# A change to a kernel

A Trainium2 kernel in raw Bass. Each change is traced through the code before it is run; then its result is given, and at the end why.

## The inputs

From the reference program:

~~~python
D_MODEL = 1024
BATCH = 1
SEQ = 256
DEPTH = 2
HEAD_DIM = 64
N_HEADS_SB = 8
N_HEADS_MOBA = 8
W_SB = N_HEADS_SB * HEAD_DIM
W_MOBA = N_HEADS_MOBA * HEAD_DIM
N_BRANCH = 2
IN_COLS = 3 * W_SB + 3 * W_MOBA + N_BRANCH * D_MODEL
SB_Q_BLOCK = 128
MOBA_BLOCK = 256
MOBA_TOPK = 3
MOBA_Q_CHUNK = 16
REL_BUCKETS = 32
REL_MAX_DIST = 128
D_FF = 3584
N_EXPERTS = 8
TOP_K = 2
D_FF_EXPERT = 3584
N_DENSE = (DEPTH + 1) // 2
N_MOE = DEPTH // 2
N_MOD = 6
EPS = 1e-6
NEG_INF = -1e30
kernel_name = 'hybrid_stickbreak_moba_moe_block'
_drawn_inputs = setup_inputs
def setup_inputs(seed: int = 0) -> dict:
    key = jax.random.key(seed)
    ks = jax.random.split(key, 20)
    f32 = jnp.float32
    def w(k, shape, fan_in, mult=1.0):
        return jax.random.normal(k, shape, f32) * (mult * fan_in ** -0.5)
    def gain(k, shape):
        return 1.0 + 0.05 * jax.random.normal(k, shape, f32)
    return {
        'x': jax.random.normal(ks[0], (BATCH, SEQ, D_MODEL), f32),
        'c': jax.random.normal(ks[1], (BATCH, D_MODEL), f32),
        'w_mod': w(ks[2], (DEPTH, D_MODEL, N_MOD * D_MODEL), D_MODEL, 0.5),
        'b_mod': 0.01 * jax.random.normal(ks[3], (DEPTH, N_MOD * D_MODEL), f32),
        'g_mix_pre': gain(ks[4], (DEPTH, D_MODEL)),
        'g_mix_post': gain(ks[5], (DEPTH, D_MODEL)),
        'g_ffn_pre': gain(ks[6], (DEPTH, D_MODEL)),
        'g_ffn_post': gain(ks[7], (DEPTH, D_MODEL)),
        'w_in': w(ks[8], (DEPTH, D_MODEL, IN_COLS), D_MODEL),
        'w_proj_sb': w(ks[9], (DEPTH, W_SB, D_MODEL), W_SB),
        'w_proj_moba': w(ks[10], (DEPTH, W_MOBA, D_MODEL), W_MOBA),
        'w_out': w(ks[11], (DEPTH, D_MODEL, D_MODEL), D_MODEL),
        'rel_bias': 0.5 * jax.random.normal(ks[12], (REL_BUCKETS, N_HEADS_MOBA), f32),
        'w1_dense': w(ks[13], (N_DENSE, D_MODEL, D_FF), D_MODEL),
        'w3_dense': w(ks[14], (N_DENSE, D_MODEL, D_FF), D_MODEL),
        'w2_dense': w(ks[15], (N_DENSE, D_FF, D_MODEL), D_FF),
        'w_router': w(ks[16], (N_MOE, D_MODEL, N_EXPERTS), D_MODEL),
        'w1_moe': w(ks[17], (N_MOE, N_EXPERTS, D_MODEL, D_FF_EXPERT), D_MODEL),
        'w3_moe': w(ks[18], (N_MOE, N_EXPERTS, D_MODEL, D_FF_EXPERT), D_MODEL),
        'w2_moe': w(ks[19], (N_MOE, N_EXPERTS, D_FF_EXPERT, D_MODEL), D_FF_EXPERT),
    }
def setup_inputs(seed=0):
    import zlib
    import numpy as np
    out = dict(_drawn_inputs(seed))
    spreads = {}
    factors = {}
    for name, (base, spread) in spreads.items():
        noise = np.random.default_rng([zlib.crc32(name.encode()), seed]).standard_normal(out[name].shape)
        drawn = base * np.exp(spread * noise) if base else spread * noise
        out[name] = __import__('jax').numpy.asarray(drawn.astype(out[name].dtype))
    for name, factor in factors.items():
        out[name] = (out[name] * factor).astype(out[name].dtype)
    return out
~~~

## The kernel

This version passes the check below. Parts that the changes do not touch are left out, as marked.

~~~python
from contextlib import ExitStack
import concourse.bass as bass
from concourse import mybir
F32 = mybir.dt.float32
F32R = mybir.dt.float32r
I32 = mybir.dt.int32
ALU = mybir.AluOpType
ACT = mybir.ActivationFunctionType
AX = mybir.AxisListType.X
P = 128
D = 1024
KC = D // P
S = 256
C = S // P
# ... lines 15 to 17 left out
NB = 512
# ... lines 19 to 21 left out
E = 8
# ... lines 23 to 41 left out
FFN_BASE = [0, 2 * FBLK]
# ... lines 43 to 58 left out
RING = _ring()
RING_POS = {entry: pos for pos, entry in enumerate(RING)}
MODS_AFTER = {s: [] for s in range(MOE0)}
# ... lines 62 to 68 stand in the diff
            return ctx.enter_context(nc.sbuf_tensor(name, shape, dt))
        def sem(name):
            return ctx.enter_context(nc.semaphore(name))
# ... lines 72 to 74 left out
        condb = sb("condb", [P, D])
        x = sb("x", [P, C, D])
        hhi = sb("hhi", [P, KC, S], F32R)
        hlo = sb("hlo", [P, KC, S], F32R)
        ohi = sb("ohi", [P, KC, S], F32R)
        olo = sb("olo", [P, KC, S], F32R)
        wide = sb("wide", [P, 2 * C * D])
        gates = wide[:].rearrange("p (c n) -> p c n", c=C)
        xn = wide[:, 0:C * D].rearrange("p (c n) -> p c n", c=C)
        yacc = wide[:, C * D:2 * C * D].rearrange("p (c n) -> p c n", c=C)
        vals = sb("vals", [P, 2, C, NB])
        h32 = vals[:].rearrange("p b c n -> p (b c n)").rearrange("p (k t) -> p k t", k=KC)
# ... lines 87 to 93 left out
        hid = qk[:, 0:C * NB].rearrange("p (c n) -> p c n", c=C)
# ... lines 95 to 103 left out
        ident = sb("ident", [P, P])
# ... lines 105 to 112 left out
        wr = sb("wr", [P, KC, E])
        ss = sb("ss", [P, 8])
# ... lines 115 to 128 left out
        rowsB = qk[0:64, 2176:2176 + P]
# ... lines 130 to 132 left out
        ps = ctx.enter_context(nc.psum_tensor("ps", [P, 8, NB], F32))
        bank = [ps[:, i, :] for i in range(8)]
# ... lines 135 to 137 left out
        hi_done = sem("hi_done")
        lo_done = sem("lo_done")
# ... lines 140 to 145 stand in the diff
        small_in = sem("small_in")
        x_in = sem("x_in")
        rel_in = sem("rel_in")
        wr_in = sem("wr_in")
# ... lines 150 to 161 left out
        sq_done = sem("sq_done")
        rstd_done = sem("rstd_done")
# ... lines 164 to 182 left out
        at_done = sem("at_done")
# ... lines 184 to 192 left out
        gps_done = sem("gps_done")
        gate_sb = sem("gate_sb")
# ... lines 195 to 201 left out
        gl_done = sem("gl_done")
# ... lines 203 to 233 left out
        def wait_at_least(eng, semaphore, value):
            if not isinstance(value, int) or value > 0:
                eng.wait_ge(semaphore, value)
        def split_hi(act, s, r=0):
            act.wait_ge(raw_full[slot(s)], dma_value(s, r))
            wait_at_least(act, unit_used, number(s, r) - SPLIT + 1)
            nc.scalar.activation(whi[:, s % SPLIT, :], raw[:, slot(s), :], ACT.Copy).then_inc(hi_done, 1)
# ... lines 241 to 245 left out
        def mod_columns(dve, i):
            pos = RING_POS[("mod", i)]
            dve.wait_ge(raw_full[pos % RAW], 16 * (pos // RAW + 1))
            for n, m in enumerate(MOD_COLUMNS[i]):
                tile = raw[:, pos % RAW, n * D:(n + 1) * D]
                nc.vector.scalar_tensor_tensor(tile, tile, 1.0, condb[:], ALU.mult, ALU.mult,
                                               accum_out=modT[:, m:m + 1]).then_inc(mod_done, 1)
        def stream_lo(dve, s):
            split_lo(dve, s)
            for i in MODS_AFTER[s]:
                mod_columns(dve, i)
# ... lines 257 to 268 left out
        @block.sync
        def _(sp):
# ... lines 271 to 276 stand in the diff
                    was, m = RING[pos - RAW]
                    if was == "unit":
                        sp.wait_ge(lo_done, m + 1)
                    else:
                        sp.wait_ge(mod_done, 2 * m + 2)
                src = pre_units[n] if kind == "unit" else mod_units[n]
                sp.dma_start(raw[:, pos % RAW, :], src).then_inc(raw_full[pos % RAW], 16)
# ... lines 284 to 289 stand in the diff
                        .then_inc(bias_in, 16)
            def load_expert(e, item):
                for j in range(4):
                    load(MOE0 + j, item * FBLK, moe_units[e * FFN_UNITS + j])
                with sp.Fori(0, FBLK - 1) as t:
# ... lines 295 to 298 left out
            with sp.Fori(0, E) as e:
                load_expert(e, e)
            sp.wait_ge(ctl_done, 1)
            over = sp.value_load(ctli[0:1, 1:2], min_val=0, max_val=EXTRA)
            with sp.If(over > 0):
                with sp.Fori(0, over) as i:
# ... lines 305 to 307 left out
            for j in range(LEAD):
                load(MOE0 + j, items * FBLK, pre_units[j])
            for j in range(LEAD):
                sp.wait_ge(raw_full[slot(MOE0 + j)], dma_value(MOE0 + j, items * FBLK))
            for c in range(C):
                sp.wait_ge(x_done, 4 * 3 + 2 * (c + 1))
                sp.dma_start(out_d[0, c * P:(c + 1) * P, :], x[:, c, :]).then_inc(x_out, 16)
            sp.wait_ge(x_out, 32)
        @block.scalar
        def _(act):
            def squares_of_x(q):
                for c in range(C):
                    if q:
                        act.wait_ge(x_done, 4 * (q - 1) + 2 * c + 2)
# ... lines 322 to 338 stand in the diff
                        split_hi(act, k)
# ... lines 340 to 351 stand in the diff
                        nc.scalar.activation(h32[:, k, c * P:(c + 1) * P], bank[2 * c][:, k * P:(k + 1) * P],
                                             ACT.Identity, scale=A[:, k:k + 1],
                                             bias=modT[:, SH[q] + k:SH[q] + k + 1]).then_inc(h32a, 1)
                if q < 3:
                    act.wait_ge(h32a, KC * q)
                    nc.scalar.activation(hhi[:, 0:4, :], h32[:, 0:4, :], ACT.Copy).then_inc(hhi_done, 1)
                    act.wait_ge(h32b, KC * q)
                    nc.scalar.activation(hhi[:, 4:8, :], h32[:, 4:8, :], ACT.Copy).then_inc(hhi_done, 1)
            def mixer(l):
# ... lines 361 to 379 left out
                def after_scores(p):
# ... lines 381 to 390 left out
                    for s in range(2):
                        nmo = 8 * l + 2 * (p - 4) + s
                        act.wait_ge(mo_max, 2 * (nmo + 1))
                        nc.scalar.activation(eb[:, s, 0:S], eb[:, s, 0:S], ACT.Exp, bias=nmx[:, 2 * s:2 * s + 1],
                                             accum_out=rs[:, 2 * s:2 * s + 1]).then_inc(mo_exp, 1)
                        nc.scalar.activation(eb[:, s, S:384], eb[:, s, S:384], ACT.Exp,
                                             bias=nmx[:, 2 * s + 1:2 * s + 2],
                                             accum_out=rs[:, 2 * s + 1:2 * s + 2]).then_inc(mo_exp, 1)
                def after_arg(p):
                    for s in range(2):
# ... lines 401 to 405 left out
                        else:
                            nc.scalar.activation(at2[:, p % 2, s, :], z, ACT.Copy).then_inc(at_done, 1)
# ... lines 408 to 446 left out
            def out_squares(q):
                act.wait_ge(rstd_done, C * (q + 1))
                if q % 2 == 0:
                    for i in range(4):
# ... lines 451 to 453 left out
                        act.wait_ge(at_done, 16 * (q // 2 + 1))
# ... lines 455 to 457 left out
                        nc.scalar.activation(scr, bank[i][:], ACT.Square,
                                             accum_out=ss[:, 2 * c + half:2 * c + half + 1]).then_inc(ysq_done, 1)
                    return
                for c in range(C):
# ... lines 462 to 468 left out
                    nc.scalar.activation(h32[:].rearrange("p k t -> p (k t)")[:, 0:D] if q == 1 else gdiag,
                                         yacc[:, c, :], ACT.Square, accum_out=ss[:, c:c + 1]).then_inc(ysq_done, 1)
            squares = [0]
            items4 = [0]
            def ffn_silu(n, t, units):
                for c in range(n):
                    act.wait_ge(unit_used, units)
                    wait_at_least(act, g_done, t * n + base_of[n])
# ... lines 477 to 497 stand in the diff
            norm(1)
            for j in range(4):
                split_hi(act, FFN0 + j + LEAD)
# ... lines 501 to 504 left out
            def block_steps(n, s0, r, t, half):
                for j in range(6):
                    if j == 5:
                        ffn_ghi(n, t, 0, half)
                    split_hi(act, s0 + j + LEAD, r)
# ... lines 510 to 524 left out
            def expert_tokens(item, half):
                wait_at_least(act, elo_done, item)
                act.wait_ge(gath_done, item * 2 + (half + 1))
                for k in range(4 * half, 4 * half + 4):
                    src = bank[2 + half][:, (k % 4) * P:(k % 4 + 1) * P]
                    nc.scalar.activation(h32e[:, k, :], src, ACT.Identity, scale=A[:, k:k + 1],
                                         bias=modT[:, SH[3] + k:SH[3] + k + 1]).then_inc(h32e_done, 1)
            def expert_hi(item):
                act.wait_ge(h32e_done, item * KC + KC)
                nc.scalar.activation(hhi[:, :, 0:P], h32e[:], ACT.Copy).then_inc(ehi_done, 1)
            act.wait_ge(lg_done, 1)
            for half in range(2):
                expert_tokens(0, half)
# ... lines 538 to 543 left out
            def expert(i):
                for j in range(4):
                    split_hi(act, MOE0 + j + LEAD, i * FBLK)
                    if j == 1:
                        ffn_silu(1, i * FBLK, i * FFN_UNITS + (MOE0 + 2))
                    if j == 2:
                        act.wait_ge(cnt_sb, 1)
# ... lines 551 to 558 stand in the diff
                                    hidden_half(q + 1))
                act.wait_ge(unit_used, i * FFN_UNITS + (MOE0 + FFN_UNITS - 4))
                expert_hi(i + 1)
                for j in range(2):
                    split_hi(act, MOE0 + FFN_UNITS + j, i * FBLK)
# ... lines 564 to 579 left out
        def _(dve):
            links = [0]
            def link(ins):
                links[0] += 1
                ins.then_inc(dve_link, 1)
                dve.wait_ge(dve_link, links[0])
            def normed(q):
                for c in range(C):
                    dve.wait_ge(rstd_done, C * q + c + 1)
                    nc.vector.tensor_scalar(xn[:, c, :], x[:, c, :], rstd[:, c:c + 1], None, ALU.mult)\
# ... lines 590 to 597 stand in the diff
                    nc.vector.scalar_tensor_tensor(A[:, k:k + 1], modT[:, SC[0] + k:SC[0] + k + 1], 1.0,
# ... lines 599 to 604 stand in the diff
                    dve.wait_ge(hhi_done, k + 1)
# ... lines 606 to 611 stand in the diff
                                             colsM[:, SH[q]:SH[q] + 16], ALU.add))
                nc.vector.scalar_tensor_tensor(A[:], modT[:, SC[q]:SC[q] + KC], 1.0,
# ... lines 614 to 620 stand in the diff
                    for k in range(4, KC):
                        nc.vector.tensor_scalar(h32[:, k, c * P:(c + 1) * P],
                                                bank[2 * c + 1][:, (k - 4) * P:(k - 3) * P], A[:, k:k + 1],
                                                modT[:, SH[q] + k:SH[q] + k + 1], ALU.mult, ALU.add)\
                            .then_inc(h32b, 1)
                if q < 3:
                    for half in range(2):
                        ks = slice(4 * half, 4 * half + 4)
                        dve.wait_ge(hhi_done, HI[q] + half + 1)
                        if half:
                            dve.wait_ge(h32b, KC * q)
                        nc.vector.tensor_tensor(hlo[:, ks, :], h32[:, ks, :], hhi[:, ks, :].bitcast(F32),
# ... lines 633 to 640 left out
            def gate_take(q, half):
                dve.wait_ge(gps_done, 2 * q + half + 1)
                src = bank[7] if q == 1 else bank[GATE_BANK[q] + half]
                nc.vector.tensor_copy(gate[:, half * NB:(half + 1) * NB], src).then_inc(gate_sb, 1)
            def residual(q):
                dve.wait_ge(gate_sb, 2 * (q + 1))
                if q == 1:
                    dve.wait_ge(yadd_done, 4 * FBLK + 4)
                for i in range(4):
# ... lines 650 to 654 left out
                    nc.vector.tensor_tensor(merged[:, c, cols], src, gate[:, cols], ALU.mult).then_inc(yg_done, 1)
                dve.wait_ge(yg_done, 4 * q + 4)
                for c in range(C):
                    dve.wait_ge(ry_done, C * q + c + 1)
                    for half in range(2):
                        cols = slice(half * NB, (half + 1) * NB)
                        nc.vector.scalar_tensor_tensor(x[:, c, cols], merged[:, c, cols], rstd[:, 4 + c:5 + c],
                                                       x[:, c, cols], ALU.mult, ALU.add).then_inc(x_done, 1)
                dve.wait_ge(x_done, 4 * q + 4)
            def mixer(l):
                base = MIX1 if l else MIX0
                q = 2 * l
                def after_scores(p):
# ... lines 668 to 688 left out
                    for s in range(2):
                        if p >= 4:
# ... lines 691 to 693 left out
                            nc.vector.tensor_scalar(eb[:, s, 0:S], eb[:, s, 0:S], rs[:, 2 * s:2 * s + 1], None,
                                                    ALU.mult).then_inc(mo_p, 1)
                            nc.vector.tensor_scalar(eb[:, s, S:384], eb[:, s, S:384], rs[:, 2 * s + 1:2 * s + 2],
                                                    None, ALU.mult).then_inc(mo_p, 1)
# ... lines 698 to 750 left out
            def ffn_g(n, t, units):
                for c in range(n):
                    dve.wait_ge(unit_used, units)
                    dve.wait_ge(silu_done, t * n + (base_of[n] + c + 1))
                    wait_at_least(dve, gT_done, t * n + base_of[n])
                    nc.vector.tensor_tensor(hid[:, c, :], silu[:, c, :], bank[(2 if n == 2 else 1) + c][:], ALU.mult)\
# ... lines 757 to 763 stand in the diff
                for half in range(2):
                    if c == 1 or half == 0:
# ... lines 766 to 772 left out
            base_of = {2: FFN_BASE[0], 1: FFN_BASE[1]}
            nc.vector.memset(ones[:], 1.0).then_inc(const, 1)
# ... lines 775 to 780 stand in the diff
            dve.wait_ge(dist_ps, 1)
            nc.vector.tensor_copy(distb[:, 0:DIST], bank[5][0:HEADS, 0:DIST]).then_inc(dist_sb, 1)
# ... lines 783 to 818 left out
            lg, cand, oh1, oh2, t5, pos, comb, mem = (rt[:, i, :, :] for i in range(8))
# ... lines 820 to 872 left out
            def combine(i, c):
                dve.wait_ge(wcur_done, i + 1)
                dve.wait_ge(comb_add, i * 4 + 1)
                for half in range(2):
                    dve.wait_ge(comb_ps, i * 4 + (2 * c + half + 1))
                    cols = slice(half * NB, (half + 1) * NB)
                    nc.vector.scalar_tensor_tensor(yacc[:, c, cols], bank[2 + half][:], cur[:, 1, c:c + 1],
                                                   yacc[:, c, cols], ALU.mult, ALU.add).then_inc(comb_add, 1)
# ... lines 881 to 923 left out
        def _(pool):
            links = [0]
            def link(ins):
                links[0] += 1
                ins.then_inc(pool_link, 1)
# ... lines 929 to 932 left out
            for tile in (ident, upper, lower):
                nc.gpsimd.memset(tile[:], {"ident": 0.0, "upper": 1.0, "lower": -1.0}[tile.name]).then_inc(pool_link, 1)
# ... lines 935 to 941 left out
            select(ident[:], ALU.not_equal, -1, 1, 0, 1.0).then_inc(const, 1)
            select(upper[:], ALU.is_gt, 1, -1, 0, 0.0).then_inc(const, 1)
            select(lower[:], ALU.is_ge, -1, 1, 0, 0.0).then_inc(const, 1)
            def inv_rms(done, wait_sem, wait_val, col, parts, at_col):
                pool.wait_ge(wait_sem, wait_val)
                src = ss[:, col:col + 1]
                if parts == 2:
                    link(nc.gpsimd.tensor_tensor(src, src, ss[:, col + 1:col + 2], ALU.add))
                link(nc.gpsimd.tensor_scalar(src, src, 1.0 / D, EPS, ALU.mult, ALU.add))
                nc.gpsimd.tensor_tensor(rstd[:, at_col:at_col + 1], src, nhalf[:, 0:1], ALU.pow).then_inc(done, 1)
            def norm(q):
# ... lines 953 to 959 stand in the diff
                        pool.wait_ge(x_done, 4 * q)
                    if q % 2 == 0:
                        inv_rms(ry_done, ysq_done, count + c + 3, 2 * c, 2, 4 + c)
                    else:
                        inv_rms(ry_done, ysq_done, count + c + 1, c, 1, 4 + c)
# ... lines 965 to 967 left out
            def mixer(l):
                for a in range(5):
                    for s in range(2):
                        if a:
                            pool.wait_ge(sb_att, 8 * l + 2 * (a - 1) + s + 1)
                            keep_earlier(a - 1, s, at_done)
# ... lines 974 to 977 left out
            def extra_items():
                pos, comb = rt[:, 5, :, :], rt[:, 6, :, :]
# ... lines 980 to 1010 left out
            for i in range(4):
                nc.gpsimd.memset(wide[:, C * D + i * NB:C * D + (i + 1) * NB], 0.0).then_inc(yadd_done, 1)
# ... lines 1013 to 1042 left out
        def _(pe):
# ... lines 1044 to 1054 left out
            def transposes(q):
                for c in range(C):
# ... lines 1057 to 1059 left out
                    for half in range(2):
                        for k in range(4):
                            kk = 4 * half + k
                            ins = nc.tensor.transpose(bank[2 * c + half][:, k * P:(k + 1) * P],
                                                      xn[:, c, kk * P:(kk + 1) * P], ident[:])
                        ins.then_inc(xT_done, 1)
            def gate_rows(q):
                pe.wait_ge(gd_done, KC * (q + 1))
# ... lines 1068 to 1070 left out
            def mixer(l):
                base = MIX1 if l else MIX0
                def rows_step(s, a_hi, a_lo, kcs, banks, first, last, between=None):
                    w_hi, w_lo = unit(s, NB)
                    for c in range(C):
                        cs = slice(c * P, (c + 1) * P)
                        for k in range(4):
                            ins = three(bank[banks[c]][:], a_hi[:, kcs + k, cs], a_lo[:, kcs + k, cs], w_hi[:, k, :],
# ... lines 1079 to 1082 left out
                def first_blocks(k):
                    w_hi, w_lo = unit(base + k, NB)
                    for j in range(4):
                        if j == 2:
                            for c in range(C):
                                cs = slice(c * P, (c + 1) * P)
                                ins = three(bank[4 + c], hhi[:, k, cs], hlo[:, k, cs], w_hi[:, j, :], w_lo[:, j, :],
                                            k == 0, k == KC - 1)
                        else:
                            for cc in range(4):
                                out = bank[2 * j + cc // 2][:, (cc % 2) * S:(cc % 2 + 1) * S]
                                cols = slice(cc * P, (cc + 1) * P)
                                ins = three(out, w_hi[:, j, cols], w_lo[:, j, cols], hhi[:, k, :], hlo[:, k, :],
                                            k == 0 and cc % 2 == 0, k == KC - 1, check=False)
                        if k == KC - 1 and j < 3:
                            ins.then_inc(first_ps, 1)
                    return ins
                def scores(p):
                    for s in range(2):
                        z = bank[4 + 2 * (p % 2) + s]
                        rows = slice(s * DH, (s + 1) * DH)
# ... lines 1104 to 1111 stand in the diff
                                             skip_group_check=True).then_inc(z_done, 1)
                        else:
# ... lines 1114 to 1116 left out
                def arguments(p):
                    for s in range(2):
# ... lines 1119 to 1125 left out
                        else:
# ... lines 1127 to 1129 left out
                            nc.tensor.transpose(z[:, S:384], eb[:, s, P:S], ident[:]).then_inc(arg_done, 1)
                def weighted(p):
# ... lines 1132 to 1136 left out
                    pe.wait_ge(at_done, 16 * l + 2 * p + 2)
                    for s in range(2):
# ... lines 1139 to 1143 left out
                        ins = nc.tensor.matmul(high[rows, :], vals[:, p // 4, 1, cols], at_p[:, s, S:384], start=False,
                                               stop=True)
                    ins.then_inc(pv_done, 1)
# ... lines 1147 to 1158 left out
                for u in range(MIX_UNITS):
                    s = base + u
                    use(s)
                    if u < FIRST:
# ... lines 1163 to 1170 left out
                        if u == 0 and l:
                            pe.wait_ge(h32a, KC * 2)
                            pe.wait_ge(h32b, KC * 2)
                        first_blocks(u).then_inc(unit_used, 1)
                    elif u < 20:
# ... lines 1176 to 1180 left out
                        if j == 4:
                            w_hi, w_lo = unit(s, NB)
                            for cc in range(4):
                                out = bank[cc // 2][:, (cc % 2) * S:(cc % 2 + 1) * S]
                                cols = slice(cc * P, (cc + 1) * P)
                                for k in range(4):
                                    kk = 4 * kh + k
                                    ins = three(out, w_hi[:, k, cols], w_lo[:, k, cols], hhi[:, kk, :], hlo[:, kk, :],
# ... lines 1189 to 1191 left out
                        else:
                            b2 = 2 * (j % 2)
                            ins = rows_step(s, hhi, hlo, 4 * kh, (b2, b2 + 1), kh == 0, kh == 1, between)
                        ins.then_inc(unit_used, 1)
                    elif u < 24:
# ... lines 1197 to 1208 left out
                        rows_step(s, ohi, olo, 4 * branch, banks, True, True, between).then_inc(unit_used, 1)
# ... lines 1210 to 1219 left out
                    if u == 23:
                        for i in range(4):
                            half, c = divmod(i, 2)
                            pe.wait_ge(mg_evac, 8 * l + 4 + 2 * half + c + 1)
                            for k in range(4):
                                kk = 4 * half + k
                                ins = nc.tensor.transpose(bank[[2, 3, 6, 4][i]][:, k * P:(k + 1) * P],
                                                          merged[:, c, kk * P:(kk + 1) * P], ident[:])
                            ins.then_inc(mT_done, 1)
                    if u == 25:
                        gate_rows(2 * l)
            def up(n, s, r, kh, banks):
                use(s, r)
                w_hi, w_lo = unit(s, NB)
                for c in range(n):
                    cs = slice(c * P, (c + 1) * P)
                    for k in range(4):
                        ins = three(bank[banks + c][:], hhi[:, 4 * kh + k, cs], hlo[:, 4 * kh + k, cs], w_hi[:, k, :],
                                    w_lo[:, k, :], kh == 0 and k == 0, kh == 1 and k == 3)
# ... lines 1239 to 1247 stand in the diff
                pe.wait_ge(silu_done, t * 2 + (2 if last else 4))
                pe.wait_ge(yadd_done, t * 4 + 4)
                for part in range(2):
                    use(s + part, r)
                    w_hi, w_lo = unit(s + part, D)
                    for c in (1, 0) if part else (0, 1):
                        for half in range(2):
                            cols = slice(half * NB, (half + 1) * NB)
                            for k in range(2):
                                hk = hidden_half(b).start + 2 * part + k
                                cs = slice(c * P, (c + 1) * P)
                                ins = three(bank[(0 if c else 4) + half][:], ohi[:, hk, cs], olo[:, hk, cs],
                                            w_hi[:, k, cols], w_lo[:, k, cols], part == 0 and k == 0,
                                            part == 1 and k == 1)
                            if part and not (c == 0 and half):
                                ins.then_inc(yp_done, 1)
                            if not part and not last and (c, half) in ((0, 1), (1, 1)):
                                if c:
                                    ins.then_inc(unit_used, 1)
                                hidden_T(2, t + 1, c)
                            elif not part and c and half:
                                ins.then_inc(unit_used, 1)
                    if part:
                        ins.then_inc(unit_used, 1)
            def expert_down(s, r, part, b, last=False):
                use(s, r)
                w_hi, w_lo = unit(s, D)
                for k in range(2):
                    kk = hidden_half(b).start + 2 * part + k
                    for half in range(2):
                        cols = slice(half * NB, (half + 1) * NB)
                        ins = three(bank[4 + half][:], ohi[:, kk, 0:P], olo[:, kk, 0:P], w_hi[:, k, cols],
                                    w_lo[:, k, cols], False, last and k == 1, check=False)
# ... lines 1281 to 1287 stand in the diff
            pe.wait_ge(rel_in, 32)
            nc.tensor.matmul(bank[5][0:HEADS, 0:DIST], relx, onehot, start=True, stop=True).then_inc(dist_ps, 1)
# ... lines 1290 to 1298 left out
            for t in range(FBLK - 1):
                s0 = FFN0 + 4 + 6 * t
                for j in range(6):
# ... lines 1302 to 1304 left out
                    if j == 2:
                        pe.wait_ge(g_done, t * 2 + 2)
# ... lines 1307 to 1312 stand in the diff
                        if j:
                            pe.wait_ge(gate_sb, 3)
# ... lines 1315 to 1320 left out
            pe.wait_ge(gate_sb, 6)
            pe.wait_ge(wr_in, 16)
            for c in range(C):
                for k in range(KC):
                    pe.wait_ge(h32b if k >= 4 else h32a, KC * 2 + 4 * c + k % 4 + 1)
                    ins = nc.tensor.matmul(bank[4][:, c * E:(c + 1) * E], h32[:, k, c * P:(c + 1) * P], wr[:, k, :],
                                           start=k == 0, stop=k == KC - 1)
            ins.then_inc(lg_done, 1)
# ... lines 1329 to 1337 left out
            def gather(item, half):
                pe.wait_ge(gat_done, item * 2 + 2)
                for k in range(4):
                    kk = 4 * half + k
                    for c in range(C):
                        ins = nc.tensor.matmul(bank[2 + half][:, k * P:(k + 1) * P], xn[:, c, kk * P:(kk + 1) * P],
                                               gat[:, c, :], start=c == 0, stop=c == C - 1)
                ins.then_inc(gath_done, 1)
            def slots_T(item):
                for c in range(C):
                    ins = nc.tensor.transpose(bank[7][:, c * P:(c + 1) * P], gat[:, c, :], ident[:])
                ins.then_inc(gatT_ps, 1)
            for half in range(2):
                gather(0, half)
            pe.wait_ge(gate_sb, 8)
            def combine(i, c):
                pe.wait_ge(gatT_sb, i + 1)
                pe.wait_ge(h32e_done, i * KC + KC)
# ... lines 1356 to 1364 left out
            def expert(i):
                pe.wait_ge(elo_done, i + 1)
                for j in range(4):
                    if j == 0:
                        pe.wait_ge(silu_done, i * FBLK + base_of[1])
                    if j == 2:
                        pe.wait_ge(g_done, i * FBLK + base_of[1])
                    up(1, MOE0 + j, i * FBLK, j % 2, j // 2)
                    if j in (1, 2):
                        combine(i, j - 1)
                    if j == 2:
# ... lines 1376 to 1383 stand in the diff
                        t = i * FBLK + tt * 2 + q
                        for j in range(6):
                            if j == 0:
                                pe.wait_ge(silu_done, t + (base_of[1] + 1))
                            if j == 2:
                                pe.wait_ge(g_done, t + (base_of[1] + 1))
                            if j < 4:
                                up(1, s0 + j, i * FBLK + tt * 2, j % 2, j // 2)
                            if j == 4:
                                pe.wait_ge(gl_done, t + (base_of[1] + 1))
# ... lines 1394 to 1398 left out
                pe.wait_ge(gl_done, i * FBLK + (base_of[1] + FBLK))
# ... lines 1400 to 1436 left out
def _ffn_units(w1, w3, w2):
# ... lines 1438 to 1445 left out
    return np.stack(units)
def _layout(inputs):
    import numpy as np
    w_mod = inputs["w_mod"]
    columns = w_mod.transpose(0, 2, 1).reshape(DEPTH * MODS, P, D)
    mods = np.stack([np.concatenate([columns[m], columns[n]], axis=1) for m, n in MOD_COLUMNS])
    mixers = [_mixer_units(*(inputs[k][layer] for k in ("w_in", "w_proj_sb", "w_proj_moba", "w_out")))
              for layer in range(DEPTH)]
# ... lines 1454 to 1460 stand in the diff
    return out
def kernel(**inputs):
    import numpy as np
# ... lines 1464 to 1466 left out
    laid = _layout({k: np.asarray(v) for k, v in inputs.items()})
    arrays = {f"in_{name}": np.ascontiguousarray(a) for name, a in laid.items()}
# ... lines 1469 to 1472 left out
    out = nc.dram_tensor("out_0", (1, S, D), F32, kind="ExternalOutput").ap()
    build(nc, *args, scratch, out)
    r = run(nc, [arrays], core_ids=[0])
    return r.results[0]["out_0"]
~~~

## The check

Each version is built for the chip and then run in the instruction-level simulator with its race detector on. The run must end, and the outputs must be finite and agree with the reference within bounds. A version can fail by a data race, a semaphore race, a deadlock, NaN or inf, wrong values, a read of memory that it has not written, or a refusal by the build. The simulator fills memory that was never written with NaN and refuses most reads of bytes that still belong to an earlier tile.

## Change 1, to the kernel above

~~~diff
--- before.py
+++ after.py
@@ -62,7 +62,7 @@
 for _pos, (_kind, _n) in enumerate(RING):
     if _kind == "mod" and _pos:
         MODS_AFTER[max(n for kind, n in RING[:_pos] if kind == "unit")].append(_n)
-def build(nc, x_d, c_d, mod_units, b_mod, g_mix_pre, g_mix_post, g_ffn_pre, g_ffn_post, pre_units,
+def build(nc, x_d, c_d, mod_units, b_mod, g_rows, pre_units,
           rel_bias, w_router, moe_units, onehot_d, dist_scratch, out_d):
     with ExitStack() as ctx:
         def sb(name, shape, dt=F32):
@@ -140,6 +140,7 @@
         unit_used = sem("unit_used")
         cond_in = sem("cond_in")
         mod_done = sem("mod_done")
+        sq1_done = sem("sq1_done")
         xT_sb = sem("xT_sb")
         first_ps = sem("first_ps")
         cnt_sb = sem("cnt_sb")
@@ -271,6 +272,7 @@
             def load(s, r, src):
                 sp.wait_ge(lo_done, number(s, r) - RAW + 1)
                 sp.dma_start(raw[:, slot(s), :], src).then_inc(raw_full[slot(s)], 16)
+            sp.dma_start(x[:], x_d.rearrange("b (c p) n -> p (b c) n", p=P)).then_inc(x_in, 16)
             sp.dma_start(condb[:], bass.AP(c_d.tensor, 0, [[0, P], [1, D]])).then_inc(cond_in, 16)
             for pos, (kind, n) in enumerate(RING):
                 if pos >= RAW:
@@ -284,6 +286,8 @@
                 if pos == 5:
                     sp.wait_ge(dist_sb, 1)
                     sp.dma_start(dist_scratch[:, 0:DIST], distb[:, 0:DIST]).then_inc(dist_out, 16)
+                if pos == 24:
+                    sp.dma_start(wr[:], w_router[0].rearrange("(k p) e -> p k e", p=P)).then_inc(wr_in, 16)
                 if pos == 7:
                     sp.wait_ge(dist_out, 16)
                     sp.dma_start(bias[:], bass.AP(dist_scratch.tensor, 0, [[1, P], [384, HEADS], [1, S]]))\
@@ -322,17 +326,21 @@
                         act.wait_ge(rstd_done, C * q)
                         act.wait_ge(xT_done, 4 * q)
                         act.wait_ge(ysq_done, squares[0])
-                    elif c == 0:
-                        act.wait_ge(x_in, 16)
                     scr = h32[:].rearrange("p k t -> p (k t)")[:, c * D:(c + 1) * D]
                     nc.scalar.activation(scr, x[:, c, :], ACT.Square, accum_out=ss[:, c:c + 1]).then_inc(sq_done, 1)
             def first_norm():
-                act.wait_ge(sq_done, C)
-                for i in range(4):
+                act.wait_ge(sq_done, 1)
+                act.wait_ge(sq1_done, 1)
+                def x_transposed(i):
                     c, half = divmod(i, 2)
                     act.wait_ge(xT_done, i + 1)
                     nc.scalar.activation(h32[:, 4 * half:4 * half + 4, c * P:(c + 1) * P],
                                          bank[i].rearrange("p (k t) -> p k t", k=4), ACT.Copy).then_inc(xT_sb, 1)
+                for i in range(2):
+                    x_transposed(i)
+                split_hi(act, 0)
+                for i in range(2, 4):
+                    x_transposed(i)
                 act.wait_ge(xT_sb, 4)
                 for k in range(KC):
                     if k:
@@ -340,12 +348,10 @@
                     act.wait_ge(ab_done, k + 1)
                     nc.scalar.activation(hhi[:, k, :], h32[:, k, :], ACT.Identity, scale=A[:, k:k + 1],
                                          bias=modT[:, k:k + 1]).then_inc(hhi_done, 1)
-                    if k == 0:
-                        split_hi(act, k)
             def norm(q):
                 squares_of_x(q)
                 act.wait_ge(ab_done, AB[q] + 1)
-                act.wait_ge(sq_done, C * (q + 1))
+                act.wait_ge(sq_done, C * q + 1)
                 for c in range(C):
                     act.wait_ge(xT_done, 4 * q + 2 * c + 1)
                     for k in range(4):
@@ -477,21 +483,19 @@
                     nc.scalar.activation(silu[:, c, :], bank[c][:], ACT.Silu).then_inc(silu_done, 1)
             def ffn_ghi(n, t, c, half):
                 act.wait_ge(gT_done, t * n + (base_of[n] + c + 1))
-                nc.scalar.activation(ohi[:, half, c * P:(c + 1) * P], bank[6][:].rearrange("p (k t) -> p k t", k=4),
+                nc.scalar.activation(ohi[:, half, c * P:(c + 1) * P], bank[6 + c][:].rearrange("p (k t) -> p k t", k=4),
                                      ACT.Copy).then_inc(gh_done, 1)
             base_of = {2: FFN_BASE[0], 1: FFN_BASE[1]}
-            act.dma_start(x[:], x_d.rearrange("b (c p) n -> p (b c) n", p=P)).then_inc(x_in, 16)
             act.dma_start(rowsM, b_mod.rearrange("l (m p) -> (l m) p", p=P)).then_inc(small_in, 16)
-            for i, g in enumerate([g_mix_pre, g_mix_post, g_ffn_pre, g_ffn_post]):
-                act.dma_start(rowsB[16 * i:16 * i + 16, :], g.rearrange("l (m p) -> (l m) p", p=P))\
-                    .then_inc(small_in, 16)
+            act.dma_start(rowsB, g_rows).then_inc(small_in, 16)
             act.dma_start(onehot, onehot_d).then_inc(rel_in, 16)
             act.wait_ge(relx_set, 1)
             act.dma_start(relx[0:BUCKETS, :], rel_bias).then_inc(rel_in, 16)
-            act.dma_start(wr[:], w_router[0].rearrange("(k p) e -> p k e", p=P)).then_inc(wr_in, 16)
+            act.wait_ge(x_in, 16)
+            nc.scalar.activation(h32[:].rearrange("p k t -> p (k t)")[:, 0:D], x[:, 0, :], ACT.Square,
+                                 accum_out=ss[:, 0:1]).then_inc(sq_done, 1)
             act.wait_ge(cond_in, 16)
             nc.scalar.activation(condb[:], condb[:], ACT.Silu).then_inc(cond_done, 1)
-            squares_of_x(0)
             first_norm()
             mixer(0)
             out_squares(0)
@@ -551,8 +555,8 @@
                         act.wait_ge(ylo_done, i * 2 + 2)
                         clear_sums()
                 expert_tokens(i + 1, 0)
+                expert_tokens(i + 1, 1)
                 ffn_ghi(1, i * FBLK, 0, hidden_half(0))
-                expert_tokens(i + 1, 1)
                 with act.Fori(0, (FBLK - 1) // 2) as tt:
                     for q in range(2):
                         block_steps(1, MOE0 + 4 + 6 * q, i * FBLK + tt * 2, i * FBLK + tt * 2 + (q + 1),
@@ -590,8 +594,8 @@
                         .then_inc(xn_done, 1)
             def first_norm():
                 dve.wait_ge(cond_done, 1)
+                mod_columns(dve, 0)
                 for k in range(KC):
-                    mod_columns(dve, k)
                     dve.wait_ge(mod_done, 2 * k + 2)
                     cols = slice(SH[0] + k, SC[0] + k + 1, KC)
                     link(nc.vector.tensor_tensor(modT[:, cols], modT[:, cols], colsM[:, cols], ALU.add))
@@ -599,6 +603,8 @@
                                                    colsB[:, G_PRE[0] + k:G_PRE[0] + k + 1], ALU.add, ALU.mult)\
                         .then_inc(ab_done, 1)
                     dve.wait_ge(ab_done, k + 1)
+                    if k == 0:
+                        mod_columns(dve, 1)
                     dve.wait_ge(xT_sb, 4)
                     link(nc.vector.tensor_scalar(eb[:, k % 2, 0:S], h32[:, k, :], A[:, k:k + 1],
                                                  modT[:, SH[0] + k:SH[0] + k + 1], ALU.mult, ALU.add))
@@ -606,6 +612,8 @@
                     nc.vector.tensor_tensor(hlo[:, k, :], eb[:, k % 2, 0:S], hhi[:, k, :].bitcast(F32), ALU.subtract)\
                         .then_inc(hlo_done, 1)
                     split_lo(dve, k)
+                    for i in range(k + 2, min(k + 3, KC)):
+                        mod_columns(dve, i)
             def norm(q):
                 dve.wait_ge(mod_done, 2 * SH_SC_UNITS[q])
                 link(nc.vector.tensor_tensor(modT[:, SH[q]:SH[q] + 16], modT[:, SH[q]:SH[q] + 16],
@@ -614,7 +622,7 @@
                                                colsB[:, G_PRE[q]:G_PRE[q] + KC], ALU.add, ALU.mult)\
                     .then_inc(ab_done, 1)
                 normed(q)
-                dve.wait_ge(sq_done, C * (q + 1))
+                dve.wait_ge(sq_done, C * q + 1)
                 dve.wait_ge(ab_done, AB[q] + 1)
                 for c in range(C):
                     dve.wait_ge(xT_done, 4 * q + 2 * c + 2)
@@ -757,7 +765,7 @@
                         .then_inc(g_done, 1)
             def ffn_glo(n, t, c, half):
                 dve.wait_ge(gh_done, t * n + (base_of[n] + c + 1))
-                nc.vector.tensor_tensor(olo[:, half, c * P:(c + 1) * P], bank[6][:].rearrange("p (k t) -> p k t", k=4),
+                nc.vector.tensor_tensor(olo[:, half, c * P:(c + 1) * P], bank[6 + c][:].rearrange("p (k t) -> p k t", k=4),
                                         ohi[:, half, c * P:(c + 1) * P].bitcast(F32), ALU.subtract)\
                     .then_inc(gl_done, 1)
             def dense_add(t, c, units):
@@ -775,6 +783,9 @@
             nc.vector.memset(nones[:], -1.0).then_inc(const, 1)
             nc.vector.memset(posI[:], -1.0).then_inc(const, 1)
             nc.vector.memset(wI[:], 0.0).then_inc(const, 1)
+            dve.wait_ge(x_in, 16)
+            nc.vector.scalar_tensor_tensor(h32[:].rearrange("p k t -> p (k t)")[:, D:2 * D], x[:, 1, :], 1.0, x[:, 1, :],
+                                           ALU.mult, ALU.mult, accum_out=ss[:, 1:2]).then_inc(sq1_done, 1)
             dve.wait_ge(cols_ps, 2)
             nc.vector.tensor_copy(colsM[:], bank[4][:, 0:DEPTH * MODS]).then_inc(cols_sb, 1)
             nc.vector.tensor_copy(colsB[:], bank[4][:, P:P + 64]).then_inc(cols_sb, 1)
@@ -953,7 +964,10 @@
                 for c in range(C):
                     if q:
                         pool.wait_ge(xn_done, C * q)
-                    inv_rms(rstd_done, sq_done, C * q + c + 1, c, 1, c)
+                    if q == 0 and c:
+                        inv_rms(rstd_done, sq1_done, 1, c, 1, c)
+                    else:
+                        inv_rms(rstd_done, sq_done, C * q + (c if q else 1), c, 1, c)
             def after(q, count):
                 for c in range(C):
                     if q:
@@ -1104,8 +1118,7 @@
                         b = 0 if p < 4 else 2
                         qT = qkT[rows, b, p % 4, :]
                         kT = qkT[rows, b + 1, p % 4, :]
-                        if p or l:
-                            pe.wait_ge(at_done, 16 * l + 2 * p)
+                        wait_at_least(pe, at_done, 16 * l + 2 * (p - 1))
                         if p < 4:
                             nc.tensor.matmul(z[:, 0:S], kT[:, 0:P], qT, start=True, stop=True)
                             nc.tensor.matmul(z[:, S:384], kT[:, P:S], qT[:, P:S], start=False, stop=True,
@@ -1239,9 +1252,9 @@
                 ins.then_inc(unit_used, 1)
             def hidden_T(n, t, c):
                 pe.wait_ge(g_done, t * n + (base_of[n] + c + 1))
-                wait_at_least(pe, gl_done, t * n + (base_of[n] + c))
+                wait_at_least(pe, gl_done, t * n + (base_of[n] + c - (n - 1)))
                 for k in range(4):
-                    ins = nc.tensor.transpose(bank[6][:, k * P:(k + 1) * P], hid[:, c, k * P:(k + 1) * P], ident[:])
+                    ins = nc.tensor.transpose(bank[6 + c][:, k * P:(k + 1) * P], hid[:, c, k * P:(k + 1) * P], ident[:])
                 ins.then_inc(gT_done, 1)
             def dense_down(t, s, r, b, last=False):
                 pe.wait_ge(gl_done, t * 2 + 2)
@@ -1281,7 +1294,7 @@
                 ins.then_inc(unit_used, 1)
             base_of = {2: FFN_BASE[0], 1: FFN_BASE[1]}
             pe.wait_ge(const, 8)
-            pe.wait_ge(small_in, 16 * 5)
+            pe.wait_ge(small_in, 16 * 2)
             nc.tensor.transpose(bank[4][:, 0:DEPTH * MODS], rowsM, ident[0:DEPTH * MODS, 0:DEPTH * MODS])\
                 .then_inc(cols_ps, 1)
             nc.tensor.transpose(bank[4][:, P:P + 64], rowsB, ident[0:64, 0:64]).then_inc(cols_ps, 1)
@@ -1307,6 +1320,8 @@
                     if j < 4:
                         up(2, s0 + j, 0, j % 2, 2 * (j // 2))
                     if j == 4:
+                        if t == 3:
+                            pe.wait_ge(gate_sb, 4)
                         dense_down(t, s0 + 4, 0, t)
                     if t == 3 and j in (0, 2):
                         pe.wait_ge(gd_done, KC * 2)
@@ -1376,8 +1391,8 @@
                         slots_T(i)
                 pe.wait_ge(comb_add, i * 4 + 5)
                 gather(i + 1, 0)
+                gather(i + 1, 1)
                 hidden_T(1, i * FBLK, 0)
-                gather(i + 1, 1)
                 with pe.Fori(0, (FBLK - 1) // 2) as tt:
                     for q in range(2):
                         s0 = MOE0 + 4 + 6 * q
@@ -1454,7 +1469,9 @@
     dense = _ffn_units(*(inputs[k][0] for k in ("w1_dense", "w3_dense", "w2_dense")))
     moe = np.concatenate([_ffn_units(*(inputs[k][0, e] for k in ("w1_moe", "w3_moe", "w2_moe"))) for e in range(E)])
     out = {"x": inputs["x"], "c": inputs["c"], "w_mod_units": mods}
-    out.update({k: inputs[k] for k in ("b_mod", "g_mix_pre", "g_mix_post", "g_ffn_pre", "g_ffn_post")})
+    out["b_mod"] = inputs["b_mod"]
+    out["g_rows"] = np.concatenate([inputs[k].reshape(-1, P) for k in ("g_mix_pre", "g_mix_post", "g_ffn_pre",
+                                                                     "g_ffn_post")])
     out["w_pre_moe"] = np.concatenate([mixers[0], dense, mixers[1]])
     out.update({k: inputs[k] for k in ("rel_bias", "w_router")})
     out["w_moe"] = moe
~~~

### Trace

1. The diff, in order.
- `build` takes `g_rows` in place of four gains; new semaphore `sq1_done`.
- SP now issues the `x` load; the `wr` load is issued at ring position 24.
- ACT squares only `x[:, 0, :]` for q=0. `first_norm` waits `sq_done` 1 and `sq1_done` 1, and `split_hi(act, 0)` moves between the copies of banks 1 and 2. `norm` waits `C*q+1`.
- `ffn_ghi`, `ffn_glo` and `hidden_T` use bank 6+c; the `gl_done` wait is loosened.
- ACT DMAs: one `rowsB` load; `wr` and `x` go.
- Expert: both token halves and both gathers precede the hidden transpose.
- DVE: `mod_columns` is called ahead; the square of `x[:, 1, :]` is added.
- Pool: new thresholds. PE `scores`: `at_done` is waited one pair less. `small_in` becomes 32. `gate_sb` 4 is waited at t=3, j=4. `_layout` gives `g_rows`.

2. Arguments and rows. `_layout` order is x, c, w_mod_units, b_mod, g_rows, w_pre_moe, rel_bias, w_router, w_moe, which matches `build`. Each gain (2, 1024) reshapes to 16 x 128, and four make 64 x 128, which is `qk[0:64, 2176:2304]`. Row 16i+m is the row the four DMAs wrote. `small_in` gets rowsM 16 and rowsB 16, total 32, and PE waits 32. The Trainium skill's DMA page says only the full count means all data landed, and 32 is the full count. This closes.

3. Is `x` landed before every first read? ACT waits `x_in` 16 and DVE waits `x_in` 16. Pool's `rstd_done` follows `sq_done`/`sq1_done`, and `normed(0)` follows `rstd_done`. SP issues `x` with no wait before it, so no cycle arises with `relx_set` either. `wr` is loaded once and PE waits `wr_in` 16 before the router. Its placement between `pos == 5` and `pos == 7` in the text does not matter. This closes.

4. Scratch and `ss`. ACT writes h32 flat 0:1024 and DVE writes 1024:2048, disjoint. `x_transposed(0)` writes h32 rows 0:4 and later ones rows 4:8, both after `sq_done` 1 and `sq1_done` 1. `ss` columns 0 and 1 are disjoint. DVE's operands are all SBUF fp32 with the same start partition, so no held pair of quadrants arises.

5. `sq_done` totals. q=0 gives 1; q=1 gives 2, 3; q=2 gives 4, 5; q=3 gives 6, 7. Pool waits for q=1, c=0: 2; c=1: 3. For q=3: 6 and 7. For q=0: `sq_done` 1, and `sq1_done` 1 for c=1. ACT and DVE wait `C*q+1`: 3, 5, 7. All agree with one producer per semaphore.

6. Does the lookahead of `mod_columns` deadlock? DVE order: mod0, mod1, lo0, mod2, lo1, mod3, and last mod7 after lo5; k=6 and 7 give empty ranges. Each mod is done once, in order, so `mod_done` 2k+2 keeps its meaning. `_ring` and RAW are left out. With an interleaving mod0, unit0, mod1, unit1, mod2 sits at position 4; with RAW=3 it needs lo0, already done, and with RAW=4 it needs mod0. Mod3 at position 6 needs lo1 or mod1, both earlier. ACT's early `split_hi(0)` needs only unit 0, which the former order could obtain with mod0 alone done. Units k>=1 are still split inside `if k:`, so `hi_done` order stays 0, 1, 2.

7. Does `split_hi(0)` before `xT_sb` 4 block DVE? DVE waits `xT_sb` 4 after mod0 and mod1; ACT needs unit 0's load and whi slot 0 free. Neither needs DVE past that point. This closes.

8. Hidden transposes, n=2. For t=3: c=0 waits `gl_done` 5, the bank 6 reader glo(2,0), whose count is 2*2+1=5. c=1 waits 6, the bank 7 reader glo(2,1). For t=0 the waits are -1 and 0, skipped. For n=1 the threshold is t+14, unchanged, in bank 6. `ohi`/`olo` columns differ by c and `half` alternates. Reader counts match.

9. Other users of bank 7. `gate_take(1, half)` reads bank 7; the gate rows of q=1 go there at t=3, j=0 and j=2. At j=4, `gate_sb` 4 (2 from q=0, 2 from q=1) closes the gate reads before `hidden_T(2, 4, 1)`. The opposite direction: `hidden_T(2, 3, 1)` is issued in `dense_down(2)`, and its last reader is glo(3,1), count 8. Is count 8 reached before the gate row at t=3, j=0? The printed waits there are `gd_done` 16 and, for j=2, `gate_sb` 3. `up` at j=0 overwrites banks 0 and 1, which hold the c=1 sums of `dense_down(2)`, so the DVE must have added them; whether glo(3,1) stands before that add on DVE is in lines left out. Open, with no printed line making it fail. `slots_T` uses bank 7 only in the expert part, after `dense_down` has waited 14. At the FFN start, `norm(1)` follows `residual(0)`, which follows `gate_sb` 2.

10. Expert order. `gather(i+1, 1)` writes bank 3 after `comb_add` i*4+5, covering both banks' combine reads, and after `gat_done` for both chunks. ACT takes `gath_done` 1 then 2, then `gT_done`, matching PE's gather, gather, transpose. `h32e` is guarded by `elo_done`. No cycle: the `comb_add` and `gat_done` waits already preceded the matmuls of the former `gather(i+1, 0)`, and ACT's order matches PE's.

11. `scores(p)` writes bank 4+2*(p%2)+s. Pair p-2 used it; `at_done` 2(p-1) counts pairs 0 to p-2: p=2 waits 2, p=7 waits 14. For l=1, p=0 it waits 14, but `out_squares(0)` already needed 16. Could ACT's increments for p=4 meet a count meant for Pool's pair 3? `weighted(3)` waits 8 on PE; if it stands before `arguments(4)`, ACT's pair 4 cannot increment earlier. `eb` reuse by pair p needs `z_done` p, which follows `arguments(p-1)` when PE issues it first; the PUM page (the Trainium skill, TensorE) states matmuls complete in program order. The interleaving is left out, as is how banks 6 and 7 are evacuated before `scores(1)`.

12. Correction to step 11: the page meant is the TensorE matmul page.

13. Weighing. Every printed count agrees, including the deliberate `gate_sb` 4. The riskiest new accesses are the gate row into bank 7 at t=3, j=0 after `hidden_T(2, 3, 1)`, and early `scores`. The printed line closing most of the latter is `wait_at_least(pe, at_done, 16 * l + 2 * (p - 1))`. The former rests on DVE order not printed. A pass is forecast, with a bank or buffer race as the main alternative.

Verdict before the run: it passes the check (chance of passing: 62 in 100).

### Result

The version passed the check. It also gave the right result on a Trainium2 chip.

## Why change 1 passed

A near version failed with a data race:

~~~text
PsumBankConflict: PSUM bank conflict (core 0): PE WRITE(ps) and the earlier DVE READ(ps) both use PSUM bank 7, partitions 0-31, and nothing orders them: the earlier instruction is DVE instruction #330 and engine PE is only synchronized with DVE instructions through #329.
Prior Instruction I-2622 : DVE TensorCopy wait:S[gps_done]>=4 out=[dt.float32@gate_set+512:[[1024, 128], [1, 512]]] in=[dt.float32@ps_set+3584:[[4096, 128], [1, 512]]]  update:S[gate_sb]++1
[cut]
~~~

From that version to this one:

~~~diff
--- before.py
+++ after.py
@@ -604,4 +604,6 @@
                         .then_inc(ab_done, 1)
                     dve.wait_ge(ab_done, k + 1)
+                    if k == 0:
+                        mod_columns(dve, 1)
                     dve.wait_ge(xT_sb, 4)
                     link(nc.vector.tensor_scalar(eb[:, k % 2, 0:S], h32[:, k, :], A[:, k:k + 1],
@@ -611,5 +613,5 @@
                         .then_inc(hlo_done, 1)
                     split_lo(dve, k)
-                    for i in {0: (1, 2), 1: (3,), 2: (4,), 3: (5,), 4: (6,), 5: (7,)}.get(k, ()):
+                    for i in range(k + 2, min(k + 3, KC)):
                         mod_columns(dve, i)
             def norm(q):
@@ -1319,4 +1321,6 @@
                         up(2, s0 + j, 0, j % 2, 2 * (j // 2))
                     if j == 4:
+                        if t == 3:
+                            pe.wait_ge(gate_sb, 4)
                         dense_down(t, s0 + 4, 0, t)
                     if t == 3 and j in (0, 2):
~~~

The most fragile place is PSUM bank 7. The change gives the second token chunk's hidden transpose `bank[6 + c]`, so `hidden_T(2, 4, 1)`, issued inside `dense_down(3)`, writes bank 7. `gate_take(1, half)` copies both gate halves out of that same bank through `src = bank[7] if q == 1`. At `t == 3`, the wait printed with `j in (0, 2)` is `gate_sb` 3, which covers only the first half's copy. The new `pe.wait_ge(gate_sb, 4)` before `dense_down` covers the second: two copies for q=0 and two for q=1 make 4.

The near version lacks that wait. Its message names the DVE `TensorCopy` with `gps_done` >= 4, reading at `ps_set+3584` (7 x 512, bank 7) into `gate_set+512`, the second half. PE was synchronized with DVE only through #329, and the copy is #330. The message does not name the PE write; `hidden_T(2, 4, 1)` is the likely one. The `mod_columns` edits touch no PSUM and do not bear on this.

The deciding rule, stated by the message and by the Trainium skill's PSUM page, is that two engines' accesses to one bank and quadrant must be ordered. Before the change, the transpose used only bank 6, so it never met this copy.

The trace in hindsight. The forecast was right. Step 9 decided it: it pairs `hidden_T(2, 4, 1)` with the gate reads of bank 7 and closes them with `gate_sb` 4. Step 4 is false in "later ones rows 4:8": `x_transposed(2)` writes rows 0:4, in columns 128:256. Step 11 is false in "p=7 waits 14": for l=0 it is 2 x 6 = 12. Neither alters the outcome. The opposite direction in step 9 and the pair interleaving in step 11 rested on left-out lines; the pass shows no fault there in the simulator, and the chip run gave the right result. The orders themselves remain unprinted.

To carry over. When a change moves a write into another PSUM bank, list every other user of that bank and check that the writer waits for the last read's count, not only for the first of several.
